# A change to a kernel

A Trainium2 kernel in raw Bass. Each change is traced through the code before it is run; then its result is given, and at the end why.

## The inputs

From the reference program:

~~~python
D_MODEL = 1024
BATCH = 1
SEQ = 512
DEPTH = 1
MIX_WIDTH = D_MODEL
HEAD_DIM = 64
NSA_HEADS = 8
NSA_KV_GROUPS = 2
HEADS_PER_GROUP = NSA_HEADS // NSA_KV_GROUPS
NSA_WIDTH = NSA_HEADS * HEAD_DIM
KV_WIDTH = NSA_KV_GROUPS * HEAD_DIM
CONV_WIDTH = MIX_WIDTH - NSA_WIDTH
CONV_GROUPS = CONV_WIDTH // HEAD_DIM
CONV_K = 3
CMP_STRIDE = 16
CMP_BLOCK = 2 * CMP_STRIDE
CMP_HIDDEN = 128
SLC_BLOCK = 64
SLC_TOPK = 8
WINDOW = 256
Q_BLOCK = 64
FORCE_BONUS = 1.0e4
N_BUCKETS = 32
MAX_DISTANCE = 128
MEM_HEADS = 4
MEM_HEAD_DIM = 64
MEM_WIDTH = MEM_HEADS * MEM_HEAD_DIM
MEM_LEN = 256
FFN_HIDDEN = -(-8 * D_MODEL // (3 * 256)) * 256
RMS_EPS = 1e-6
NEG_INF = -1e30
IN_SIZES = (NSA_WIDTH,) + (KV_WIDTH,) * 6 + (3 * NSA_HEADS,) + (CONV_WIDTH,) * 3
IN_WIDTH = sum(IN_SIZES)
IN_SPLITS = tuple(int(s) for s in np.cumsum(IN_SIZES)[:-1])
CHUNK = 64
LEFT_CHUNKS = 8
A_HEADS = 8
A_HEAD_DIM = 64
A_WIDTH = A_HEADS * A_HEAD_DIM
REL_CLIP = 128
B_HEADS = 4
B_HEAD_DIM = 128
def setup_inputs(seed=0):
    out = dict(first_inputs(seed))
    for name, value in second_inputs(seed + 1).items():
        if name != "x":
            out[name + "_2"] = value
    return out
def setup_inputs(seed=0):
    import zlib
    import numpy as np
    out = dict(_drawn_inputs(seed))
    spreads = {}
    factors = {'b_ada_2': 6.157,
     'norm1_g_2': 8.0,
     'conv_w_2': 4.907,
     'conv_b_2': 64.0,
     'b_igate_2': 64.0,
     'b_fgate_2': 5.329,
     'rel_bias_2': 8.0,
     'mlstm_norm_g_2': 22.005,
     'norm2_g_2': 8.0,
     'final_g_2': 7.875}
    for name, (base, spread) in spreads.items():
        noise = np.random.default_rng([zlib.crc32(name.encode()), seed]).standard_normal(out[name].shape)
        drawn = base * np.exp(spread * noise) if base else spread * noise
        out[name] = __import__('jax').numpy.asarray(drawn.astype(out[name].dtype))
    for name, factor in factors.items():
        out[name] = (out[name] * factor).astype(out[name].dtype)
    return out
~~~

## The kernel

This version passes the check below. Parts that the changes do not touch are left out, as marked.

~~~python
from contextlib import ExitStack
import math
import numpy as np
import concourse.bass as bass
from concourse import mybir
F32 = mybir.dt.float32
F32R = mybir.dt.float32r
U32 = mybir.dt.uint32
ALU = mybir.AluOpType
ACT = mybir.ActivationFunctionType
AX = mybir.AxisListType
P = 128
T = 512
NT = T // P
D = 1024
KD = D // P
NH, HD = 8, 64
# ... lines 18 to 59 left out
N_SMALL = small_columns()
C_ID, C_ONE, C_IOTA, C_SEL, C_TRI, C_ROW = 0, 128, 256, 384, 896, 1024
# ... lines 62 to 96 left out
    out.append(tile_k(i["w_out"][0]))
# ... lines 98 to 162 left out
def build(nc, weights, x_in, mem_in, smalls_in, consts_in, sel_in, win_in, cmp_in, band_in, out):
    ctx = ExitStack()
    with ctx:
        def sb(name, shape, dt=F32):
            return ctx.enter_context(nc.sbuf_tensor(name, shape, dt))
        def sem(name):
            return ctx.enter_context(nc.semaphore(name))
# ... lines 170 to 177 left out
        small = sb("small", [P, N_SMALL])
# ... lines 179 to 200 left out
        prob = at(0, 4, T)
        probT = at(2048, 2, T)
        least = at(3072, 96)
        total = at(3168, 96)
# ... lines 205 to 210 left out
        bias_sel = at(17472, NH, T)
        bias_win = at(21568, NH, 384)
        bias_cmp = at(24640, NH, NT, 32)
# ... lines 214 to 226 left out
        q_split = split("late_queries_split", h_base, 0, NH, 2 * P)
# ... lines 228 to 249 left out
        bias_band = at(17920, NH, T)
# ... lines 251 to 304 left out
        bank = [ctx.enter_context(nc.psum_tensor(f"bank{n}", [P, T], F32)) for n in range(6)]
# ... lines 306 to 310 left out
        ident = const[:, C_ID:C_ID + P]
        ones = const[:, C_ONE:C_ONE + P]
        iota = const[:, C_IOTA:C_IOTA + P]
        rowmask = const[:, C_ROW:C_ROW + 1]
# ... lines 315 to 320 stand in the diff
        rcol_done = sem("token_columns_done")
        rcol_ready = sem("token_columns_ready")
        ff_silu = sem("ff_silu")
# ... lines 324 to 349 left out
        dve_chain = sem("dve_chain")
# ... lines 351 to 355 left out
        logits_ready = sem("logits_ready")
        qk_done = sem("qk_done")
        prob_ready = sem("prob_ready")
        prob_turned = sem("prob_turned")
        probT_ready = sem("probT_ready")
        pv_done = sem("pv_done")
        head_out = sem("head_group_out")
        cmp_logits = sem("cmp_logits")
        cmp_shifted = sem("cmp_shifted")
        cmp_prob = sem("cmp_prob")
# ... lines 366 to 457 left out
        first, takers, bank_of, tile_of, tiles_ = {}, "", [], [], 0
# ... lines 459 to 464 left out
        assert tiles_ == KINDS.count("S")
# ... lines 466 to 500 left out
        U_WIN, U_SEL, U_MEM, U_BAND = 0, 32, 64, 80
        G_WIN, G_CMP, G_SEL, G_MEM, G_BAND, GROUPS = 0, 4, 8, 12, 16, 20
        S_BANK = (0, 1, 6, 7)
        def nsa_unit(i):
            return i // NH, (i % NH) // 2 + 4 * (i % 2)
        def win_blocks(i):
            return min(i // NH + 1, 3)
        def causal_blocks(i):
            return i // NH + 1
# ... lines 510 to 612 left out
        def _(pool):
            flat_biases = [b.rearrange("p a b -> p (a b)")[:, n:n + D] for b in (bias_win, bias_sel)
                           for n in range(0, NH * b.shape[2], D)]
# ... lines 616 to 620 left out
            def add_square(idx, k):
# ... lines 622 to 631 left out
                nc.gpsimd.tensor_tensor(sum_, before, sq[:, n % 2, :], ALU.add).then_inc(sq_summed, 1)
            half = [slice(g * HD, (g + 1) * HD) for g in range(2)]
            def attention_parts():
                pool.wait_ge(logits_ready, U_WIN + 18)
# ... lines 636 to 639 left out
                for n in range(NH):
# ... lines 641 to 647 left out
            def memory_squares():
                pool.wait_ge(mem_loaded, 16)
                nc.gpsimd.tensor_tensor(mem_acc, memT[:, 0, :], memT[:, 0, :], ALU.mult).then_inc(mem_squared, 1)
                for k in range(1, KD):
# ... lines 652 to 654 left out
                    last = nc.gpsimd.tensor_tensor(mem_acc, mem_acc, mem_sq, ALU.add)
                    last.then_inc(mem_squared if k < KD - 1 else sq_ready, 1)
            def add_chunks(n, y):
                pool.wait_ge(y_scaled, len(BY_POOL) * (n + 1))
                pool.wait_ge(rstd_for_pool, n + 1)
                for i, k in enumerate(BY_POOL):
                    nc.gpsimd.tensor_tensor(y[:, k, :], y[:, k, :], rstd[:, :], ALU.mult).then_inc(y_multiplied, 1)
                    pool.wait_ge(y_multiplied, len(BY_POOL) * n + i + 1)
                    nc.gpsimd.tensor_tensor(xT[:, k, :], xT[:, k, :], y[:, k, :], ALU.add).then_inc(y_added, 1)
            count = 0
            for n, kind in enumerate(KINDS):
                if kind != "S":
                    continue
# ... lines 668 to 671 left out
                if count == tile_of[first["w_out"]] + 2:
                    attention_parts()
# ... lines 674 to 678 left out
                for idx, name in POOLED.items():
                    for k in range(1, KD - 1):
                        if tile_of[first[name] + k] + 2 == count:
                            add_square(idx, k)
                if count == tile_of[first["ffn"] + 1] + 1:
                    add_chunks(0, yT)
                if count == tile_of[first["cv2"] + 1] + 1:
# ... lines 686 to 709 left out
        @block.scalar
        def _(act_e):
            a = nc.scalar
            def link(ins, n=[0]):
# ... lines 714 to 723 stand in the diff
                if n >= 2:
                    act_e.wait_ge(sq_summed, n - 1)
                a.activation(sq[:, n % 2, 0:free], src(k), ACT.Square).then_inc(sq_ready, 1)
            def root(idx, width, free=T):
# ... lines 728 to 730 left out
                link(a.activation(rms[:, 0:free], bank[7][:, 0:free], ACT.Ln, bias=eps[:, 0:1], scale=1.0 / width))
                if idx in ADDS:
                    a.activation(bank[6][:, :], rms[:, :], ACT.Exp, scale=-0.5).then_inc(rstd_ready, 1)
                    if idx in SHARED:
                        a.activation(rstd[:, :], rms[:, :], ACT.Exp, scale=-0.5).then_inc(rstd_for_pool, 1)
                    return
                a.activation(rstd[:, 0:free], rms[:, 0:free], ACT.Exp, scale=-0.5).then_inc(rstd_ready, 1)
# ... lines 738 to 755 left out
            def high(name, k, dst, free=T, shift=None):
                n = split_base[name] + k
                act_e.wait_ge(full_ready, full_base[name] + k + 1)
                if shift is not None:
                    a.activation(dst, whole(n)[:, 0:free], ACT.Identity, bias=shift(k)).then_inc(high_ready, 1)
                    return
                a.activation(dst, whole(n)[:, 0:free], ACT.Copy).then_inc(high_ready, 1)
            def raw_high(idx, k, gain):
                a.activation(h_split[:, 0, k, :], xT[:, k, :], ACT.Copy, scale=gain(k)).then_inc(high_ready, 1)
# ... lines 765 to 767 left out
            split_tiles = [n for n, kind in enumerate(KINDS) if kind == "S"]
            w_count = [0]
            def weight_high(j, ahead=1):
                upto = tile_of[j] + 1
                if ahead and upto < len(split_tiles) and split_tiles[upto] <= split_tiles[upto - 1] + 4:
                    upto += 1
                cast_upto(upto)
            def cast_upto(upto):
                while w_count[0] < min(upto, len(split_tiles)):
                    s = w_count[0]
                    w_count[0] += 1
                    n = split_tiles[s]
                    act_e.wait_ge(tile_loaded[n % RING], 16 * (n // RING + 1))
                    if s - 2 in last_job:
                        act_e.wait_ge(proj_done, last_job[s - 2] + 1)
                    elif s >= 2:
                        act_e.wait_ge(w_used, s - 1)
                    a.activation(w_split[:, s % 2, 0, :], ring[:, n % RING, :], ACT.Copy).then_inc(w_high, 1)
            def take(j, dst, func=ACT.Copy, scale=1.0, m=P, n=T, bias=0.0):
                weight_high(j)
                act_e.wait_ge(proj_done, j + 1)
                return a.activation(dst, bank[bank_of[j]][0:m, 0:n], func, scale=scale, bias=bias).then_inc(evac_act, 1)
            def take_whole(n, dst):
                weight_high(first[WHOLE[n]])
                act_e.wait_ge(whole_scaled, n + 1)
                a.activation(dst, bank[2][:, :], ACT.Identity, bias=whole_bias[:, n:n + 1]).then_inc(evac_act, 1)
            def exponential(u0, i, blocks, col):
                u, w = u0 + i, P * blocks(i)
                act_e.wait_ge(logits_ready, u + 1)
                a.activation(prob[:, u % 4, 0:w], prob[:, u % 4, 0:w], ACT.Exp, scale=-1.0,
                             bias=least[:, col(i):col(i) + 1],
                             accum_out=total[:, col(i):col(i) + 1]).then_inc(prob_ready, 1)
            def softmax(u0, units, blocks, col, after=None, begun=0):
                for pair in range(units // 2 + 1):
                    for half in range(2):
                        i = 2 * pair + half
                        if begun <= i < units:
                            exponential(u0, i, blocks, col)
                        i -= 2
                        if i >= 0:
                            u, w = u0 + i, P * blocks(i)
                            act_e.wait_ge(prob_turned, u + 1)
                            if u >= 2:
                                act_e.wait_ge(pv_done, u - 1)
                            a.activation(probT[:, u % 2, 0:w], bank[2 + u % 2][:, 0:w],
                                         ACT.Copy).then_inc(probT_ready, 1)
                    if after:
                        after(pair)
# ... lines 816 to 822 stand in the diff
                square(0, k, lambda k: xT[:, k, :])
                if k == 4:
                    weight_high(first["qk"] + 1, ahead=0)
            root(0, D)
            act_e.dma_start(bias_sel, sel_in.rearrange("p (a b) -> p a b", a=NH)).then_inc(bias_loaded, 16)
            act_e.dma_start(bias_win, win_in.rearrange("p (a b) -> p a b", a=NH)).then_inc(bias_loaded, 16)
            act_e.dma_start(bias_cmp, cmp_in.rearrange("p (a b c) -> p a b c", a=NH, b=NT)).then_inc(bias_loaded, 16)
            for k in range(8):
                weight_high(first["qk"] + k)
            j = first["conv"]
            for k in range(5):
                weight_high(j + k)
            act_e.wait_ge(cmp_zeroed, 1)
            for kv in range(2):
# ... lines 837 to 840 left out
                if kv == 0:
                    a.activation(hid[:, :, 0:NCMP], hidden_[:, 0:2], ACT.Gelu_apprx_tanh,
                                 bias=pe_sum[:, 0:1]).then_inc(cmp_gelu, 1)
                else:
                    a.activation(hid_four[:, :, :, 0:NCMP], hidden_[:, 0:2].unsqueeze(2).to_broadcast([P, 2, 4, NCMP]),
                                 ACT.Gelu_apprx_tanh, bias=pe_sum[:, 1:2]).then_inc(cmp_gelu, 1)
            weight_high(j + 5)
# ... lines 848 to 855 left out
            for k in range(6, 12):
                weight_high(j + k)
# ... lines 858 to 864 left out
            weight_high(j, ahead=0)
# ... lines 866 to 868 left out
            win_col = lambda i: i // NH * NH + nsa_unit(i)[1]
            for i in range(2):
                exponential(U_WIN, i, win_blocks, win_col)
            act_e.wait_ge(rcol_ready, 1)
            for t in range(NT):
                take(j + t, vtok[:, t, :], n=408, scale=rcol[:, t:t + 1])
            act_e.wait_ge(*taken(j + 3))
            a.activation(gsig, vtok[:, :, 384:408], ACT.Exp, scale=-1.0).then_inc(gates_exp, 1)
            def beside_window(pair):
                if pair == 2:
                    act_e.dma_start(memT, mem_in.rearrange("k p m -> p k m")).then_inc(mem_loaded, 16)
                    weight_high(first["w_out"])
# ... lines 881 to 887 stand in the diff
                if t >= 2:
# ... lines 889 to 894 stand in the diff
                a.activation(sq[:, 0, :], o_tok[:, t, :], ACT.Square,
                             accum_out=o_mean[:, 0, t:t + 1]).then_inc(o_square, 1)
            def beside_selected(pair):
                if pair % 3 == 0 and pair // 3 - 1 in range(4):
# ... lines 899 to 906 stand in the diff
            act_e.wait_ge(o_square, NT)
            link(a.activation(o_mean[:, 1, :], o_mean[:, 0, :], ACT.Ln, bias=eps[:, 0:1], scale=1.0 / 512))
            a.activation(o_mean[:, 1, :], o_mean[:, 1, :], ACT.Exp, scale=-0.5).then_inc(o_rms, 1)
            for c in range(4):
                act_e.wait_ge(o_turned, c + 1)
                a.activation(merged[:, 0, c, :], bank[(6, 7, 2, 3)[c]][:, :], ACT.Copy,
                             scale=sm("gn_nsa", c)).then_inc(o_high, 1)
            def memory_highs(k):
# ... lines 915 to 921 stand in the diff
            take_and_norm(3, "w_out", yT, between=memory_highs)
            for k in range(2):
                take(first["mk"] + k, mk[:, k, :], n=NM)
            weight_high(first["mv"], ahead=0)
# ... lines 926 to 932 left out
            cast_upto(tile_of[first["mq"]] + 1)
# ... lines 934 to 937 left out
            weight_high(first["mq"])
# ... lines 939 to 943 left out
            weight_high(first["mo"])
            softmax(U_MEM, 16, lambda i: 2, lambda i: i)
            highs("om", om_split)
            def scale_for_pool(idx, y, gain, k):
                if k in BY_POOL:
                    act_e.wait_ge(sq_ready, norm_base[idx] + k + 1)
                    a.activation(y[:, k, :], y[:, k, :], ACT.Copy, scale=sm(gain, k)).then_inc(y_scaled, 1)
            def after_output(k):
                scale_for_pool(5, yT, "norm3", k)
                if k == KD - 1:
                    weight_high(first["ffn"] + 1)
# ... lines 955 to 961 left out
            cast_upto(tile_of[first["ffn"] + 1] + 2)
            for m in range(KF):
                j = first["ffn"] + 2 * m
                weight_high(j)
                act_e.wait_ge(*taken(j))
                a.activation(ff_gate[:, m % 2, :], ff_gate[:, m % 2, :], ACT.Silu).then_inc(ff_silu, 1)
                weight_high(j + 1)
# ... lines 969 to 977 left out
            act_e.dma_start(bias_band, band_in.rearrange("p (a b) -> p a b", a=NH)).then_inc(band_loaded, 16)
            weight_high(first["cv2"] + 1)
            norm(8, lambda k: xT[:, k, :], D, ready=lambda k: chunk_added(7, k))
            highs(8, h_split, shift=lambda k: mod[:, k:k + 1])
            def conv2_silu(k):
                act_e.wait_ge(conv2_acc, k + 1)
                a.activation(cv2[:, k, :], conv_acc[:, k % 2, :], ACT.Silu,
                             bias=sm("conv_b2", k)).then_inc(conv2_ready, 1)
# ... lines 986 to 992 left out
            take(first["if"], row_i, ACT.Identity, m=BH, bias=sm("b_if", 0, 1, BH))
            cast_upto(tile_of[first["vb"]])
# ... lines 995 to 998 left out
            for t in range(NT):
                j = first["vb"] + t
                weight_high(j)
# ... lines 1002 to 1004 left out
            cast_upto(tile_of[first["vb"]] + 3)
            act_e.wait_ge(f_row, 1)
            link(a.activation(row_a, row_f, ACT.Abs))
            link(a.activation(row_a, row_a, ACT.Exp, scale=-1.0))
            a.activation(row_a, row_a, ACT.Ln, bias=eps[0:BH, 1:2]).then_inc(rows_ln, 1)
            for t in range(NT):
                take(first["va"] + t, va[:, t, :])
                if t == 0:
                    act_e.wait_ge(rows_m, 1)
                    a.activation(row_f, row_f, ACT.Exp, scale=-1.0).then_inc(rows_exp, 1)
# ... lines 1015 to 1020 left out
            def head_inverse(h):
                mean, inverse = den[:, 4 * h:4 * h + 4], den[:, 16 + 4 * h:20 + 4 * h]
                act_e.wait_ge(hb_sq, h + 1)
                link(a.activation(inverse, mean, ACT.Ln, bias=eps[:, 0:1], scale=1.0 / P))
                a.activation(inverse, inverse, ACT.Exp, scale=-0.5).then_inc(hb_inverse, 1)
            def decay(i):
# ... lines 1027 to 1032 left out
                last = a.activation(wdec[:, i % 2, 0:P], wdiag[:, i % 2, :], ACT.Exp, scale=-1.0, bias=b_s)
                if w > P:
                    last = a.activation(wdec[:, i % 2, P:w], mrow[h % 2][:, (s + 1) * P:T], ACT.Exp,
                                        scale=-1.0, bias=b_s)
# ... lines 1037 to 1066 left out
            for i in range(2):
                exponential(U_BAND, i, causal_blocks, lambda i: i)
            take(first["qk2"] + 7, qk2[:, 7, :])
            weight_high(first["branch"])
            softmax(U_BAND, 32, causal_blocks, lambda i: i, begun=2)
            weight_high(first["branch"] + 2, ahead=0)
            highs("ya", ya_split)
            for m in range(KD):
                j = first["branch"] + 4 * m
                for g in range(2):
                    jg = j + g
                    weight_high(jg)
# ... lines 1079 to 1083 left out
            weight_high(first["w_out2"], ahead=0)
            high("y2", KD - 1, y2_split[:, 0, KD - 1, :])
            log_exp_table()
            for k in range(KD):
                weight_high(first["w_out2"] + k)
                if k == KD - 1:
                    weight_high(first["pq"] + 1)
# ... lines 1091 to 1140 left out
            for e in range(NE):
# ... lines 1142 to 1145 left out
                if e == FIRST_SPREAD - 3:
                    act_e.wait_ge(best_ready, 1)
                    a.activation(expd, expd, ACT.Exp).then_inc(best_exp, 1)
# ... lines 1149 to 1175 left out
        def _(dve):
            v = nc.vector
            chain = [0]
            def link(ins):
                chain[0] += 1
                ins.then_inc(dve_chain, 1)
                dve.wait_ge(dve_chain, chain[0])
            v.memset(rms[:, :], 0.0).then_inc(zeroed, 1)
            v.memset(eps[:, 0:1], EPS).then_inc(dve_chain, 1)
# ... lines 1185 to 1191 stand in the diff
                make(k, whole(n)[:, 0:free]).then_inc(full_ready, 1)
            def low(name, k, dst, free=T, shift=None):
                n = split_base[name] + k
                dve.wait_ge(high_ready, n + 1)
                if shift is not None:
                    v.scalar_tensor_tensor(out=dst(1), in0=whole(n)[:, 0:free], scalar=shift(k), in1=dst(0),
                                           op0=ALU.add, op1=ALU.subtract).then_inc(low_ready, 1)
# ... lines 1199 to 1206 left out
            def norm(idx, src, dst, gain, free=T, shift=None, add=False):
# ... lines 1208 to 1214 left out
                for k in range(NORMS[idx]):
                    one = v.scalar_tensor_tensor(out=src(k) if add else dst(k), in0=src(k), scalar=gain(k),
                                                 in1=rstd[:, 0:free], op0=ALU.mult, op1=ALU.mult)
                    if add:
                        link(one)
                        v.tensor_tensor(dst(k), dst(k), src(k), ALU.add).then_inc(normed, 1)
                    else:
                        one.then_inc(normed, 1)
            def times_gain(tile_, gain, done):
                dve.wait_ge(tile_loaded[tile_ % RING], 16 * (tile_ // RING + 1))
                by_chunk = lambda w: w.rearrange("p (k m) -> p k m", k=KD)
                v.tensor_tensor(by_chunk(whole_weight), by_chunk(ring[:, tile_ % RING, :]),
                                gain.unsqueeze(2).to_broadcast([P, KD, P]), ALU.mult).then_inc(done, 1)
# ... lines 1228 to 1240 left out
            def scaled(j, dst, scale=1.0):
                dve.wait_ge(proj_done, j + 1)
                v.scalar_tensor_tensor(out=dst, in0=bank[bank_of[j]][:, :], scalar=scale, in1=rstd[:, :],
                                       op0=ALU.mult, op1=ALU.mult).then_inc(evac_dve, 1)
            def add_output(idx, y, gain, banks):
                mine = [k for k in range(KD) if not (idx in SHARED and k in BY_POOL)]
                dve.wait_ge(rstd_ready, idx + 1)
                for i, k in enumerate(mine):
# ... lines 1249 to 1253 left out
                    v.tensor_tensor(xT[:, k, :], xT[:, k, :], product_, ALU.add).then_inc(
# ... lines 1255 to 1260 left out
            def leave(group, heads, col, where, gate=None, adds=None, scaled=False):
                o = bank[4 + group % 2][:, 0:heads * HD].rearrange("p (h d) -> p h d", h=heads)
                by = rrec[:, col:col + heads]
                if not scaled:
                    link(v.reciprocal(by, total[:, col:col + heads]))
                if scaled:
                    dve.wait_ge(head_out, group)
                    by = rgate[:, col:col + heads]
                elif gate is not None:
                    by = rgate[:, col:col + heads]
                    link(v.tensor_tensor(by, rrec[:, col:col + heads], gate, ALU.mult))
                by = by.unsqueeze(2).to_broadcast([P, heads, HD])
                if adds is None:
                    v.tensor_tensor(where, o, by, ALU.mult).then_inc(head_out, 1)
                    return
                part = sq[:, 1, 0:heads * HD].rearrange("p (h d) -> p h d", h=heads)
# ... lines 1277 to 1300 stand in the diff
                    if after:
                        after(pair)
            def pair_tokens(j, kv):
                dve.wait_ge(proj_done, j + 1)
# ... lines 1305 to 1314 left out
                                  [P, 8, 16, 2])).then_inc(cmp_pe_ready, 1)
            v.memset(kcmp_diag, 0.0)
            v.memset(hid_four, 0.0)
            v.memset(vcmp_diag, 0.0).then_inc(cmp_zeroed, 1)
# ... lines 1319 to 1324 stand in the diff
                else:
                    scaled(first["qk"] + k, qk[:, k, :], QS if k < 4 else 1.0)
            dve.wait_ge(rcol_done, 1)
            v.tensor_copy(rcol[:, :], bank[7][:, 0:NT]).then_inc(rcol_ready, 1)
            for j in range(4):
# ... lines 1330 to 1336 left out
                for k in range(1, 3):
                    link(v.scalar_tensor_tensor(out=y[:, k:T], in0=cx[:, 0:T - k], scalar=sm("conv_w", 4 * k + j),
                                                in1=y[:, k:T], op0=ALU.mult, op1=ALU.add))
                v.tensor_tensor(cc, cb, y, ALU.mult).then_inc(conv_ready, 1)
            dve.wait_ge(bias_negated, NEGATED)
            def sel_bias(i):
                t, h = nsa_unit(i)
                return bias_sel[:, h, 384 - P * t:T]
            def win_bias(i):
                t, h = nsa_unit(i)
                return bias_win[:, h, max(256 - P * t, 0):384]
            def o_heads(t):
                return o_tok[:, t, :].rearrange("p (h d) -> p h d", h=NH)
            def window_out(t):
                if t == 0:
                    dve.wait_ge(gates_exp, 1)
                    link(v.tensor_scalar(gsig, gsig, 1.0, None, ALU.add))
                    link(v.reciprocal(gsig, gsig))
                    link(v.tensor_scalar(gsig[:, 0, 0:24:3], gsig[:, 0, 0:24:3], rowmask, None, ALU.mult))
                leave(G_WIN + t, NH, NH * t, o_heads(t), gate=gsig[:, t, 2:24:3])
# ... lines 1357 to 1366 left out
            def attention_parts(pair):
                if pair == 11:
                    keys_in_other_half()
# ... lines 1370 to 1390 stand in the diff
            for t in range(NT):
                dve.wait_ge(cmp_valued, t + 1)
                leave(G_CMP + t, NH, 64 + NH * t, o_heads(t), adds=G_WIN + t, scaled=True)
            def selected_out(t):
                leave(G_SEL + t, NH, 32 + NH * t, o_heads(t), gate=gsig[:, t, 1:24:3], adds=G_CMP + t)
# ... lines 1396 to 1398 left out
            def split_conv(pair):
                k, step = divmod(pair - 2, 3)
                if pair == 2:
                    dve.wait_ge(rstd_ready, 2)
                if k in range(4) and step == 0:
# ... lines 1404 to 1410 stand in the diff
                v.tensor_scalar(o_tok[:, t, :], o_tok[:, t, :], o_mean[:, 1, t:t + 1], None,
                                ALU.mult).then_inc(o_normed, 1)
            for c in range(4):
# ... lines 1414 to 1421 left out
            attend(U_MEM, 16, MH, lambda i: 2, None, lambda i: i,
# ... lines 1423 to 1433 left out
            def ada_tile(c):
# ... lines 1435 to 1443 left out
                else:
                    dve.wait_ge(ada_used, c)
                    ins = v.scalar_tensor_tensor(out=sums, in0=w, scalar=condT[:, c % KD:c % KD + 1], in1=sums,
                                                 op0=ALU.mult, op1=ALU.add)
# ... lines 1448 to 1465 left out
            v.tensor_tensor(mod[:, :], bank[6][:, 0:48], sm("b_ada", 0, 48), ALU.add).then_inc(mod_ready, 1)
            dve.wait_ge(mod_ready, 1)
            link(v.scalar_tensor_tensor(out=gmod[:, 0:8], in0=mod[:, 8:16], scalar=1.0, in1=sm("norm1_2", 0, 8),
                                        op0=ALU.add, op1=ALU.mult))
            link(v.scalar_tensor_tensor(out=gmod[:, 8:16], in0=mod[:, 32:40], scalar=1.0, in1=sm("norm2_2", 0, 8),
                                        op0=ALU.add, op1=ALU.mult))
# ... lines 1472 to 1480 left out
            for k in range(8):
# ... lines 1482 to 1487 left out
                for d in range(1, 4):
                    one = v.scalar_tensor_tensor(out=y[:, d:T], in0=u[:, 0:T - d],
                                                 scalar=sm("conv_w2", 8 * (3 - d) + k), in1=y[:, d:T],
                                                 op0=ALU.mult, op1=ALU.add)
# ... lines 1492 to 1497 left out
            v.tensor_scalar(row_f, row_f, sm("b_if", 1, 1, BH), None, ALU.add).then_inc(f_row, 1)
# ... lines 1499 to 1501 left out
            link(v.tensor_tensor_scan(row_a, row_b, row_f, 0.0, ALU.add, ALU.add))
            link(v.tensor_tensor(row_b, row_i, row_a, ALU.subtract))
            link(v.tensor_tensor_scan(row_i, row_b, row_b, 0.0, ALU.max, ALU.max))
            v.tensor_tensor(row_f, row_a, row_i, ALU.add).then_inc(rows_m, 1)
            dve.wait_ge(cols_out, 1)
            scale = P ** -0.5
            dve.wait_ge(conv2_ready, 8)
            def head_square(h):
# ... lines 1510 to 1512 left out
                v.tensor_reduce(den[:, 4 * h:4 * h + 4], head_sq, AX.X, ALU.add).then_inc(hb_sq, 1)
# ... lines 1514 to 1518 left out
            for i in range(BH * NT + 1):
                if i < BH * NT:
# ... lines 1521 to 1525 left out
                    v.tensor_tensor(wdiag[:, i % 2, :], mrow[h % 2][:, s * P:(s + 1) * P],
                                    const[:, C_TRI:C_TRI + P], ALU.add).then_inc(diag_ready, 1)
# ... lines 1528 to 1585 left out
            for k in range(8):
                j = first["w_out2"] + k
                dve.wait_ge(proj_done, j + 1)
                v.scalar_tensor_tensor(out=xT[:, k, :], in0=bank[bank_of[j]][:, :], scalar=mod[:, 16 + k:17 + k],
                                       in1=xT[:, k, :], op0=ALU.mult, op1=ALU.add).then_inc(evac_dve, 1)
# ... lines 1591 to 1720 left out
            def axpy(j):
# ... lines 1722 to 1728 left out
                v.scalar_tensor_tensor(out=wide[:, :], in0=rows_, scalar=coef[:, j:j + 1], in1=wide[:, :],
                                       op0=ALU.mult, op1=ALU.add).then_inc(gather_used, 1)
# ... lines 1731 to 1765 left out
            for k in range(KD):
                dve.wait_ge(peer_turned, k + 1)
                v.scalar_tensor_tensor(out=xT[:, k, :], in0=bank[2 + k % 2][:, :], scalar=mod[:, 40 + k:41 + k],
                                       in1=xT[:, k, :], op0=ALU.mult, op1=ALU.add).then_inc(x3_ready, 1)
# ... lines 1770 to 1772 left out
        def _(pe):
# ... lines 1774 to 1800 left out
            def keep_busy(count, b=5):
                for n in range(count):
                    mm(bank[b][:, :], ones, const[:, 0:T], start=True, stop=True)
# ... lines 1804 to 1873 left out
            def token_major(x, n, tiles=NT, per=2, before=None):
                width = D // per
                j = job[0]
                job[0] += tiles
                for q in range(KD // per):
# ... lines 1879 to 1881 left out
                    for t in range(tiles):
                        if q == 0:
                            bank_free(j + t)
                        for c in range(per):
                            k = q * per + c
# ... lines 1887 to 1893 left out
            def score(u, w, q, k, last=True):
                if u >= 4:
                    pe.wait_ge(logits_ready, u - 3)
                ins = mm(bank[S_BANK[u % 4]][:, 0:w], q, k, start=True, stop=last)
                if last:
                    ins.then_inc(qk_done, 1)
            def score_rest(u, w, q, k):
                mm(bank[S_BANK[u % 4]][:, 0:w], q, k, start=False, stop=True).then_inc(qk_done, 1)
            def attend(u0, g0, units, per, q, k, blocks, head, vals, before_turn=None, begun=0, busy=(0, 0),
                       after_turn=None, rest=lambda i: None):
                def scores(pair):
                    both = [i for i in (2 * pair, 2 * pair + 1) if i >= begun]
                    for i in both:
                        score(u0 + i, P * blocks(i), q(i), k(i), last=rest(i) is None)
                    for i in both:
                        if rest(i):
                            score_rest(u0 + i, P * blocks(i), *rest(i))
                def turn_prob(i):
                    u = u0 + i
                    pe.wait_ge(prob_ready, u + 1)
                    if u >= 2:
                        pe.wait_ge(probT_ready, u - 1)
                    for c in range(blocks(i)):
                        last = nc.tensor.transpose(bank[2 + u % 2][:, c * P:(c + 1) * P],
                                                   prob[:, u % 4, c * P:(c + 1) * P], ident)
                    last.then_inc(prob_turned, 1)
                def values(i):
                    u, g, h = u0 + i, g0 + i // per, head(i)
                    pe.wait_ge(probT_ready, u + 1)
                    if i % per == 0 and g >= 2:
                        pe.wait_ge(head_out, g - 1)
                    for c in range(blocks(i)):
                        last = mm(bank[4 + g % 2][:, h * HD:(h + 1) * HD], probT[:, u % 2, c * P:(c + 1) * P],
                                  vals(i, c), start=(c == 0), stop=(c == blocks(i) - 1))
                    last.then_inc(pv_done, 1)
                for pair in range(units // 2 + 2):
                    if pair == 1 and after_turn:
                        before_turn()
                        turn_prob(0)
                        turn_prob(1)
                        keep_busy(1)
                        after_turn()
                    if pair < units // 2:
                        scores(pair)
                    if pair == 1 and before_turn and not after_turn:
                        before_turn()
                    for half in range(2):
                        if pair >= 2:
                            values(2 * (pair - 2) + half)
                        if (2 if after_turn else 1) <= pair <= units // 2:
                            turn_prob(2 * (pair - 1) + half)
                    if pair < 2:
                        keep_busy(busy[pair], (3, 5)[pair])
            def turn_chosen(t):
                pe.wait_ge(chosen_ready, t + 1)
                for n in range(3):
                    last = nc.tensor.transpose(bank[2 + t][:, n * P:(n + 1) * P],
                                               chosen[:, 1 + t, n * P:(n + 1) * P], ident)
                last.then_inc(chosen_turned, 1)
            def turn(count, src, free, base):
                for c in range(count):
                    if c >= 2:
                        pe.wait_ge(free, base + c - 1)
                    for t in range(NT):
                        last = nc.tensor.transpose(bank[2 + c % 2][:, t * P:(t + 1) * P],
# ... lines 1959 to 1969 stand in the diff
                return ready
            dense(1, h_split, ready=split_and_sum(0))
            square_sum(0, KD - 1)
# ... lines 1973 to 1975 left out
            for t in range(NT):
                last = mm(bank[7][:, t:t + 1], rstd[:, t * P:(t + 1) * P], ident[:, 0:1], start=True, stop=True)
# ... lines 1978 to 2001 left out
            def nsa_head(i):
                return nsa_unit(i)[1]
            def nsa_q(i):
                t, h = nsa_unit(i)
                g = h // 4
                return qk[g * HD:(g + 1) * HD, h % 4, t * P:(t + 1) * P]
            def nsa_k(i, branch, lo):
                t, h = nsa_unit(i)
                g = h // 4
                return qk[g * HD:(g + 1) * HD, 6 + branch, lo * P:(t + 1) * P]
            def selected_q(i):
                t, h = nsa_unit(i)
                return q_split[:, h, (t - 2) * P:(t - 1) * P] if t >= 2 else nsa_q(i)
            def selected_k(i):
                t, h = nsa_unit(i)
                if t < 2:
                    return nsa_k(i, 0, 0)
                if i == 2 * NH:
                    pe.wait_ge(q_low, NH)
                    pe.wait_ge(k_copied, 2)
                    pe.wait_ge(k_lowered, 2)
                return k_twice[:, h // 4, 0:(t + 1) * P]
            def selected_rest(i):
                t, h = nsa_unit(i)
# ... lines 2026 to 2028 left out
            def nsa_v(i, branch, c):
                g = nsa_unit(i)[1] // 4
                a0 = 256 * branch + g * HD
                return vtok[:, c, a0:a0 + HD]
            def first_near(i):
                return max(i // NH - 2, 0)
            def sum_conv(q):
                if q == 3:
                    pe.wait_ge(*taken(first["conv"] + 11))
                    for i in range(2):
                        score(U_WIN + i, P * win_blocks(i), nsa_q(i), nsa_k(i, 1, first_near(i)))
# ... lines 2040 to 2045 left out
            token_major(h_split, 408, before=sum_conv)
            pe.wait_ge(rstd_ready, 2)
            attend(U_WIN, G_WIN, 32, NH, nsa_q, lambda i: nsa_k(i, 1, first_near(i)), win_blocks, nsa_head,
                   lambda i, c: nsa_v(i, 1, first_near(i) + c),
# ... lines 2050 to 2081 stand in the diff
                        if c == 0:
                            pe.wait_ge(o_normed, t + 1)
                        if c == 1:
                            pe.wait_ge(rstd_ready, 3)
                        last = nc.tensor.transpose(bank[(6, 7, 2, 3)[c]][:, t * P:(t + 1) * P],
                                                   o_tok[:, t, c * P:(c + 1) * P], ident)
# ... lines 2088 to 2091 left out
            pe.wait_ge(logits_ready, U_MEM)
# ... lines 2093 to 2119 left out
            token_major(m_split, NM, tiles=2, per=4)
# ... lines 2121 to 2125 left out
            attend(U_MEM, G_MEM, 16, MH,
                   lambda i: mq[(i % 2) * HD:(i % 2 + 1) * HD, (i % MH) // 2, (i // MH) * P:(i // MH + 1) * P],
                   lambda i: mk[(i % 2) * HD:(i % 2 + 1) * HD, (i % MH) // 2, :], lambda i: 2,
                   lambda i: i % MH, lambda i, c: mv[:, c, (i % MH) * HD:(i % MH + 1) * HD], busy=(2, 2))
# ... lines 2130 to 2140 left out
            keep_busy(3)
# ... lines 2142 to 2274 left out
            attend(U_BAND, G_BAND, 32, NH, band_q, band_k, causal_blocks, lambda i: i % NH,
                   lambda i, c: va[:, c, (i % NH) * HD:(i % NH + 1) * HD],
                   before_turn=lambda: pe.wait_ge(full_ready, full_base["yb"] + 4), begun=2, busy=(0, 1),
# ... lines 2278 to 2408 left out
~~~

## The check

Each version is built for the chip and then run in the instruction-level simulator with its race detector on. The run must end, and the outputs must be finite and agree with the reference within bounds. A version can fail by a data race, a semaphore race, a deadlock, NaN or inf, wrong values, a read of memory that it has not written, or a refusal by the build. The simulator fills memory that was never written with NaN and refuses most reads of bytes that still belong to an earlier tile. The race detector takes semaphore waits and drains, with what follows from them, as order. Queue order serves between TensorE's matmuls and transposes, except in the row-tile case below; on another engine it does not order a compute instruction's write after an earlier compute instruction's read, whatever the distance. It also counts as data races, when nothing orders them, two engines on one PSUM bank and 32-partition quadrant, reads included; two matmuls from different row tiles of one tiling mode into one bank and quadrant; and two Pool instructions in which different Q7 cores both read or both write the same 16 partitions, the cores being counted from each operand's start partition. A wait on an engine's compute instruction covers its earlier compute instructions. Most reads of SBUF or PSUM bytes last written under another tensor's name are refused, padding included.

## Change 1, to the kernel above

~~~diff
--- before.py
+++ after.py
@@ -315,6 +315,7 @@
         def sm(name, k=0, n=1, rows=P):
             a = SMALL[name][0] + k
             return small[0:rows, a:a + n]
+        smalls_in_sem = sem("small_vectors_loaded")
         consts_in_sem = sem("consts_loaded")
         zeroed = sem("rms_zeroed_at_first")
         x_loaded = [sem(f"x_loaded{k}") for k in range(KD)]
@@ -714,10 +715,10 @@
                 n[0] += 1
                 ins.then_inc(act_chain, 1)
                 act_e.wait_ge(act_chain, n[0])
-            act_e.dma_start(small[:, :], smalls_in).then_inc(consts_in_sem, 16)
+            act_e.dma_start(small[:, :], smalls_in).then_inc(smalls_in_sem, 16)
             for k in range(0, KD, 2):
                 act_e.dma_start(xT[:, k, :], x_in[k]).then_inc(x_loaded[k], 16)
-                if k == 0:
+                if k == 2:
                     act_e.dma_start(const[:, :], consts_in).then_inc(consts_in_sem, 16)
             def square(idx, k, src, free=T):
                 n = norm_base[idx] + k
@@ -816,7 +817,7 @@
             log_exp_table()
             weight_high(first["qk"], ahead=0)
             act_e.wait_ge(eps_set, 1)
-            act_e.wait_ge(consts_in_sem, 32)
+            act_e.wait_ge(smalls_in_sem, 16)
             for k in range(KD):
                 act_e.wait_ge(x_loaded[k], 16)
                 raw_high(0, k, lambda k: sm("norm0", k))
@@ -881,7 +882,8 @@
             softmax(U_WIN, 32, win_blocks, win_col, after=beside_window, begun=2)
             for t in range(NT):
                 act_e.wait_ge(cmp_shifted, t + 1)
-                a.activation(prob[:, t, 0:256], prob[:, t, 0:256], ACT.Exp, scale=-1.0).then_inc(cmp_prob, 1)
+                a.activation(prob[:, t, 256:512], prob[:, t, 256:512], ACT.Exp, scale=-1.0).then_inc(cmp_prob, 1)
+            sel_col = lambda i: 32 + i // NH * NH + nsa_unit(i)[1]
             for t in range(NT):
                 act_e.wait_ge(cmp_turned, 1 + t)
                 act_e.wait_ge(pv_done, U_SEL)
@@ -889,6 +891,9 @@
                     act_e.wait_ge(cmp_valued, t - 1)
                 a.activation(probT[:, t % 2, 0:256], bank[2 + t % 2][:, 0:256],
                              ACT.Copy).then_inc(cmp_turned_out, 1)
+                if t in (1, 2):
+                    exponential(U_SEL, 2 * t - 2, causal_blocks, sel_col)
+                    exponential(U_SEL, 2 * t - 1, causal_blocks, sel_col)
             def square_rows(t):
                 act_e.wait_ge(head_out, G_SEL + t + 1)
                 wait(act_e, o_square, t)
@@ -899,8 +904,7 @@
                     high(1, pair // 3 - 1, conv_split[:, pair // 3 - 1, 1, :])
                 if pair % 4 == 0 and pair >= 8:
                     square_rows(pair // 4 - 2)
-            softmax(U_SEL, 32, causal_blocks, lambda i: 32 + i // NH * NH + nsa_unit(i)[1],
-                    after=beside_selected)
+            softmax(U_SEL, 32, causal_blocks, sel_col, begun=4, after=beside_selected)
             root(2, D, NM)
             for t in range(3, NT):
                 square_rows(t)
@@ -915,7 +919,7 @@
                 if k == KD - 1:
                     weight_high(first["mk"] + 1, ahead=0)
                 if k < 2:
-                    weight_high(first["w_out"] + k + 1)
+                    cast_upto(tile_of[first["w_out"]] + 4)
                     for c in range(4 * k, 4 * k + 4):
                         high(2, c, m_split[:, 0, c, :], NM)
             cast_upto(tile_of[first["w_out"]] + 3)
@@ -1185,7 +1189,7 @@
             chain[0] += 1
             dve.wait_ge(dve_chain, 1)
             v.memset(eps[:, 1:2], 1.0).then_inc(eps_set, 1)
-            dve.wait_ge(consts_in_sem, 32)
+            dve.wait_ge(smalls_in_sem, 16)
             def value(name, k, make, free=T):
                 n = split_base[name] + k
                 wait(dve, low_ready, n - 1)
@@ -1277,24 +1281,25 @@
                 link(v.tensor_tensor(part, o, by, ALU.mult))
                 dve.wait_ge(head_out, adds + 1)
                 v.tensor_tensor(where, where, part, ALU.add).then_inc(head_out, 1)
-            def attend(u0, units, per, blocks, bias, col, done, after=None):
+            def logits(u0, i, blocks, bias, col):
+                u, w = u0 + i, P * blocks(i)
+                dve.wait_ge(qk_done, u + 1)
+                if u >= 4:
+                    dve.wait_ge(prob_turned, u - 3)
+                x, s = prob[:, u % 4, 0:w], bank[S_BANK[u % 4]][:, 0:w]
+                if bias is None:
+                    v.tensor_scalar(x, s, 0.0, 3.0e38, ALU.add, ALU.min,
+                                    accum_out=least[:, col(i):col(i) + 1]).then_inc(logits_ready, 1)
+                else:
+                    v.tensor_tensor_reduce(x, s, bias(i), 1.0, 3.0e38, ALU.add, ALU.min,
+                                           least[:, col(i):col(i) + 1]).then_inc(logits_ready, 1)
+            def attend(u0, units, per, blocks, bias, col, done, after=None, begun=0, last=None):
                 for pair in range(units // 2 + 3):
                     for i in (2 * pair, 2 * pair + 1):
-                        if i >= units:
-                            continue
-                        u, w = u0 + i, P * blocks(i)
-                        dve.wait_ge(qk_done, u + 1)
-                        if u >= 4:
-                            dve.wait_ge(prob_turned, u - 3)
-                        x, s = prob[:, u % 4, 0:w], bank[S_BANK[u % 4]][:, 0:w]
-                        if bias is None:
-                            v.tensor_scalar(x, s, 0.0, 3.0e38, ALU.add, ALU.min,
-                                            accum_out=least[:, col(i):col(i) + 1]).then_inc(logits_ready, 1)
-                        else:
-                            v.tensor_tensor_reduce(x, s, bias(i), 1.0, 3.0e38, ALU.add, ALU.min,
-                                                   least[:, col(i):col(i) + 1]).then_inc(logits_ready, 1)
+                        if begun <= i < units:
+                            logits(u0, i, blocks, bias, col)
                     behind = 2 * (pair - 2)
-                    if behind > 0 and behind % per == 0:
+                    if behind > 0 and behind % per == 0 and (last is None or behind <= last):
                         n = behind // per - 1
                         dve.wait_ge(pv_done, u0 + (n + 1) * per)
                         done(n)
@@ -1319,6 +1324,7 @@
             for k in range(KD):
                 raw_low(0, k, lambda k: sm("norm0", k))
             late_rstd(0)
+            dve.wait_ge(consts_in_sem, 16)
             for k in range(8):
                 if k in (4, 5):
                     pair_tokens(first["qk"] + k, k - 4)
@@ -1370,21 +1376,27 @@
                 if 12 <= pair < 16:
                     query_low(2 * pair - 24)
                     query_low(2 * pair - 23)
+            sel_col = lambda i: 32 + i // NH * NH + nsa_unit(i)[1]
             attend(U_WIN, 32, NH, win_blocks, win_bias, lambda i: i // NH * NH + nsa_unit(i)[1], window_out,
-                   after=attention_parts)
+                   after=attention_parts, last=3 * NH)
+            dve.wait_ge(prob_turned, U_SEL)
             for t in range(NT):
                 dve.wait_ge(cmp_logits, t + 1)
-                x = prob[:, t, 0:256].rearrange("p (h n) -> p h n", h=NH)
+                x = prob[:, t, 256:512].rearrange("p (h n) -> p h n", h=NH)
                 low_ = least[:, 64 + NH * t:64 + NH * t + NH]
-                link(v.tensor_tensor(x, bank[S_BANK[t]][:, 0:256].rearrange("p (h n) -> p h n", h=NH),
+                link(v.tensor_tensor(x, bank[S_BANK[t]][:, 256:512].rearrange("p (h n) -> p h n", h=NH),
                                      bias_cmp[:, :, t, :], ALU.add))
                 link(v.tensor_reduce(low_, x, AX.X, ALU.min))
                 v.tensor_tensor(x, x, low_.unsqueeze(2).to_broadcast([P, NH, 32]),
                                 ALU.subtract).then_inc(cmp_shifted, 1)
-            for t in range(NT):
-                dve.wait_ge(cmp_prob, t + 1)
-                link(v.tensor_reduce(total[:, 64 + NH * t:64 + NH * t + NH],
-                                     prob[:, t, 0:256].rearrange("p (h n) -> p h n", h=NH), AX.X, ALU.add))
+            dve.wait_ge(pv_done, U_SEL)
+            window_out(NT - 1)
+            for i in range(4):
+                logits(U_SEL, i, causal_blocks, sel_bias, sel_col)
+            for t in (0, 2):
+                dve.wait_ge(cmp_prob, t + 2)
+                link(v.tensor_reduce(total[:, 64 + NH * t:64 + NH * t + 2 * NH].rearrange("p (t h) -> p t h", t=2),
+                                     prob[:, t:t + 2, 256:512].rearrange("p t (h n) -> p t h n", h=NH), AX.X, ALU.add))
             link(v.reciprocal(rrec[:, 64:96], total[:, 64:96]))
             link(v.tensor_tensor(rgate[:, 64:96].rearrange("p (t h) -> p t h", t=NT),
                                  rrec[:, 64:96].rearrange("p (t h) -> p t h", t=NT), gsig[:, :, 0:24:3], ALU.mult))
@@ -1404,7 +1416,7 @@
                     value(1, k, conv_value)
                 if k in range(4) and step == 2:
                     low(1, k, lambda part: conv_split[:, k, 1 + part, :])
-            attend(U_SEL, 32, NH, causal_blocks, sel_bias, lambda i: 32 + i // NH * NH + nsa_unit(i)[1], selected_out,
+            attend(U_SEL, 32, NH, causal_blocks, sel_bias, sel_col, selected_out, begun=4,
                    after=split_conv)
             dve.wait_ge(o_rms, 1)
             for t in range(NT):
@@ -1959,11 +1971,13 @@
                                                    src[:, t, c * P:(c + 1) * P], ident)
                     last.then_inc(turned, 1)
             pe.wait_ge(zeroed, 1)
-            for n in range(8):
+            for n in range(6):
                 mm(bank[5][:, :], rms[:, 0:P], rms[:, :], start=True, stop=True)
-            pe.wait_ge(consts_in_sem, 32)
             def split_and_sum(idx):
                 def ready(k):
+                    if k == 1:
+                        pe.wait_ge(smalls_in_sem, 16)
+                        pe.wait_ge(consts_in_sem, 16)
                     if k:
                         square_sum(idx, k - 1)
                     pe.wait_ge(low_ready, split_base[idx] + k + 1)
@@ -2050,32 +2064,38 @@
                    before_turn=lambda: pe.wait_ge(*taken(first["vtok"] + 3)), begun=2, busy=(0, 2))
             pe.wait_ge(logits_ready, U_SEL)
             for t in range(NT):
-                by_group = bank[S_BANK[t]][:, 0:256].rearrange("p (g h n) -> p h g n", g=2, h=4)
+                by_group = bank[S_BANK[t]][:, 256:512].rearrange("p (g h n) -> p h g n", g=2, h=4)
                 for h in range(4):
                     last = mm(by_group[:, h], qk[:, h, t * P:(t + 1) * P], kcmp_diag, start=True, stop=True)
                 last.then_inc(cmp_logits, 1)
             def cmp_values(t):
                 pe.wait_ge(cmp_turned_out, 1 + t)
+                if t >= 2:
+                    pe.wait_ge(logits_ready, U_SEL + 1)
+                    keep_busy(4 - t, 0)
                 pe.wait_ge(head_out, G_CMP + t - 1)
                 for g in range(2):
                     last = mm(bank[4 + t % 2][:, g * 256:(g + 1) * 256], probT[:, t % 2, g * P:(g + 1) * P],
                               vcmp_diag[:, g].rearrange("p a b -> p (a b)"), start=True, stop=True)
                 last.then_inc(cmp_valued, 1)
             pe.wait_ge(probT_ready, U_SEL)
-            keep_busy(4, 3)
+            keep_busy(2, 3)
+            for i in range(4):
+                pe.wait_ge(cmp_shifted, i + 1)
+                score(U_SEL + i, P * causal_blocks(i), selected_q(i), selected_k(i))
             for t in range(NT):
                 pe.wait_ge(cmp_prob, t + 1)
                 if t >= 2:
                     pe.wait_ge(cmp_turned_out, t - 1)
                 for g in range(2):
-                    last = nc.tensor.transpose(bank[2 + t % 2][:, g * P:(g + 1) * P], prob[:, t, g * P:(g + 1) * P], ident)
+                    last = nc.tensor.transpose(bank[2 + t % 2][:, g * P:(g + 1) * P], prob[:, t, 256 + g * P:256 + (g + 1) * P], ident)
                 last.then_inc(cmp_turned, 1)
                 if t:
                     cmp_values(t - 1)
             cmp_values(NT - 1)
             pe.wait_ge(cmp_shifted, NT)
             attend(U_SEL, G_SEL, 32, NH, selected_q, selected_k, causal_blocks, nsa_head,
-                   lambda i, c: nsa_v(i, 0, c), busy=(4, 0), rest=selected_rest)
+                   lambda i, c: nsa_v(i, 0, c), begun=4, rest=selected_rest)
             def turn_merged():
                 for c in range(4):
                     for t in range(NT):
~~~

### Trace

1. Hunks in order.
- New semaphore `smalls_in_sem`; `small` increments it, `const` moves to `k == 2` on `consts_in_sem`.
- ScalarE waits `smalls_in_sem` 16 instead of `consts_in_sem` 32.
- ScalarE compressed Exp moves to `prob[:, t, 256:512]`; four selected `exponential` calls (u = 32..35) move into the cmp copy loop; `softmax(U_SEL, begun=4)`.
- `memory_highs` uses `cast_upto(tile_of[first["w_out"]] + 4)`.
- VectorE waits `smalls_in_sem`; `logits` is split out; `attend` gains `begun`, `last`; `consts_in_sem` 16 after `late_rstd(0)`.
- VectorE window `attend` stops at `last=24`; cmp uses columns 256:512 of `prob` and of banks 0, 1, 6, 7; `window_out(3)` and four `logits` come after; totals are reduced in pairs.
- TensorE: 6 warm-ups, constant waits move to `ready(1)`; cmp scores go to columns 256:512; four early `score` calls; `keep_busy(4 - t, 0)` in `cmp_values`; `attend(begun=4)`.

2. Constants. TensorE reads `ones` in `square_sum`, first called at k = 1, directly after the two new waits. VectorE reads `iota`, `rowmask`, `C_TRI` after its new wait, as far as printed. ScalarE's printed operands are `sm(...)` and `eps`. Each semaphore now carries one DMA, so 16 means landed. Uses of `const` in the left-out lines cannot be checked.

3. `cast_upto(tile + 4)` casts s up to tile + 3, one past the `+ 3` call before `take_and_norm`. It waits for `proj_done` of tile + 1's last job or for `w_used`. That job needs a free bank and casts already issued. `take_and_norm`, `bank_free` and `last_job` are left out, so no cycle can be shown.

4. Cmp scores on TensorE follow `pe.wait_ge(logits_ready, U_SEL)` = 32, so all window reads of banks 0, 1, 6, 7 are done. Each matmul has `start=True, stop=True` and writes 64 columns within 256:512. VectorE reads exactly those columns after `cmp_logits` t + 1, and tile t lies in its own bank.

5. VectorE write of `prob[:, t, 256:512]`. Window units 28..31 have 3 blocks, columns 0:384, so they overlap 256:384. The old cover was `pv_done` 32 in `done(3)`, which is now skipped because behind = 32 > 24. The new `dve.wait_ge(prob_turned, U_SEL)` covers the transposes of u = 31 and, through `prob_ready`, the Exps. The `after(pair)` call still runs for every pair.

6. Early scores. u = 32..35, i = 0..3, t = 0, w = 128, banks 0, 1, 6, 7, columns 0:128. Is VectorE still reading that bank? `pe.wait_ge(cmp_shifted, i + 1)` follows the add that reads `bank[S_BANK[i]]`, chained by `link`. `logits_ready` 29..32 is already met. The `start=True` clears bits only, and the cmp data have been consumed. `qk_done` becomes 33..36, matching `u + 1`.

7. `window_out(3)` reads bank 5 (group 3) after `pv_done` 32 and raises `head_out` to 4. `keep_busy(2, 3)` writes bank 3 after `probT_ready` 32. `cmp_values(0)` waits `head_out` 3 and writes bank 4, last read by group 2. `cmp_values(1)` waits 4 and writes bank 5. Counts keep their order because `window_out(3)` still precedes `leave(G_CMP)`.

8. Early `logits` write `prob[:, 0..3, 0:128]` while ScalarE and TensorE use columns 256:512 of the same slots, which are disjoint SBUF bytes. `prob_turned` 29..32 is met. `least` columns are 32 + {0, 4, 1, 5}, and `total` columns are the same. Window group 3 reads `total[:, 24:32]`, cmp uses 64:96. The paired reduce waits `cmp_prob` 2, then 4: out [P, 2, 8] at 64:80 and 80:96, input [P, 2, 8, 32], which together fill 64:96.

9. Deadlock? VectorE order: four shifts, `window_out(3)`, logits 32..35, totals, `leave` 4..7. ScalarE: Exp ×4, copy 0, copy 1, exponentials 32, 33 (`logits_ready` 33, 34), copy 2 (`cmp_turned` 3, `cmp_valued` 1), exponentials 34, 35, copy 3. TensorE: scores, turn 0, turn 1, values 0, turn 2 (`cmp_turned_out` 1), values 1, turn 3, values 2 (`head_out` 5 needs `cmp_valued` 1), values 3. Every wait is raised by something earlier in another stream that does not depend back.

10. `keep_busy(4 - t, 0)` writes all of bank 0, twice at t = 2 and once at t = 3. Bank 0 holds score 32, read by `logits(32)`, which raises `logits_ready` to 33 = `U_SEL + 1`. The wait closes it. The next use is `score(36)`, same queue, which waits 33. Bank 1 is untouched. `ones` and `const[:, 0:T]` are loaded by then.

11. Selected `attend` on TensorE, `begun=4`. Pair 0 issues nothing (`keep_busy(0)`). Pair 1 runs `turn_prob(0)`, u = 32, writing bank 2 after `prob_ready` 33 and `probT_ready` 31. The last reader of bank 2 is copy t = 2, of bank 3 copy t = 3; `cmp_values(3)` waited `cmp_turned_out` 4 earlier on this queue. Both are covered. Pair 2 scores u = 36, 37 then `values(0)`, with g = 8 waiting `head_out` 7.

12. ScalarE `probT` write in the selected softmax. With `begun=4`, pair 0 and pair 1 issue no exponential; pair 1 copies u = 32 into `probT[:, 0, 0:128]` after `prob_turned` 33 and `pv_done` 31. The last reader of slot 0 is `cmp_values(2)`, of slot 1 `cmp_values(3)`. `prob_turned` 33 is a TensorE transpose issued after both, and a wait on it covers the engine's earlier compute instructions. ScalarE's own earlier writes to the slot precede those matmuls through `cmp_turned_out`.

13. VectorE selected logits u = 36.. write slot 0, columns 0:128 for t = 0, up to 0:384 from i = 16. They wait `prob_turned` 33, later than all cmp transposes on TensorE. The earlier VectorE reduce reads are `link`ed. In VectorE pairs 0 and 1 only `split_conv` runs, and it acts from pair 2 with `rstd_ready` 2. ScalarE's `beside_selected` acts from pair 3 (`high(1, 0)`), against `value(1, 0)` at VectorE pair 2. `low` at pair 4 needs ScalarE pair 3, which needs logits 38, 39 from VectorE pair 3, as before.

14. Remaining risk: does the early selected work read something made later? `selected_q`/`selected_k` for t = 0 are plain `qk` slices. `sel_bias` reads `bias_sel[:, h, 384:512]`, behind `bias_negated`. For t ≥ 2 the scores go through `q_split` and `selected_rest`, whose lines are left out. The early scores use `last=True`; `selected_rest` for t < 2 is not printed, while `q_split` holds only two tiles, consistent with no rest at t = 0.

15. The cmp `leave` calls read banks 4, 5 behind `cmp_valued`, unchanged. `sq[:, 1]` as `part` is unchanged, and `window_out` has `adds=None`. The `gsig` reads in `window_out(3)` and the later `rgate` product are reads only; `rrec[:, 24:32]` is `link`ed.

16. Weighing. No fault follows from the printed lines. The riskiest new accesses are the VectorE write to `prob[:, t, 256:512]`, closed by `dve.wait_ge(prob_turned, U_SEL)`, and the bank 0 filler, closed by `pe.wait_ge(logits_ready, U_SEL + 1)`. The unseen parts are `const` readers on ScalarE and Pool and the `+ 4` cast. The version should pass.

Verdict before the run: it passes the check (chance of passing: 77 in 100).

### Result

The version passed the check. It also gave the right result on a Trainium2 chip.

## Why change 1 passed

A near version failed with a data race:

~~~text
PsumBankConflict: PSUM bank conflict (core 0): PE WRITE(bank0) and the earlier DVE READ(bank0) both use PSUM bank 0, partitions 0-31, and nothing orders them: the earlier instruction is DVE instruction #150 and engine PE is only synchronized with DVE instructions through #147.
Prior Instruction I-7787 : DVE TensorTensor wait:S[cmp_logits]>=1 out=[dt.float32@arena_set+256:[[28400, 128], [1, 256]]] in=[dt.float32@bank0_set+256:[[512, 128], [1, 256]], dt.float32@arena_set+24640:[[28400, 128], [128, 8], [1, 32]]] op=AluOpType.add  update:S[dve_chain]++1
[cut]
~~~

From that version to this one:

~~~diff
--- before.py
+++ after.py
@@ -2069,6 +2069,4 @@
                     last = mm(by_group[:, h], qk[:, h, t * P:(t + 1) * P], kcmp_diag, start=True, stop=True)
                 last.then_inc(cmp_logits, 1)
-            for i in range(4):
-                score(U_SEL + i, P * causal_blocks(i), selected_q(i), selected_k(i))
             def cmp_values(t):
                 pe.wait_ge(cmp_turned_out, 1 + t)
@@ -2082,5 +2080,8 @@
                 last.then_inc(cmp_valued, 1)
             pe.wait_ge(probT_ready, U_SEL)
-            keep_busy(3, 3)
+            keep_busy(2, 3)
+            for i in range(4):
+                pe.wait_ge(cmp_shifted, i + 1)
+                score(U_SEL + i, P * causal_blocks(i), selected_q(i), selected_k(i))
             for t in range(NT):
                 pe.wait_ge(cmp_prob, t + 1)
~~~

The riskiest new access is the four early `score(U_SEL + i, ...)` matmuls. They write columns 0:128 of `bank[S_BANK[i]]`, the same banks 0, 1, 6, 7 whose columns 256:512 VectorE reads in the add with `bias_cmp[:, :, t, :]`. Disjoint columns give no protection. The Trainium skill, "PSUM — Partial Sum Buffer", states that two engines on one bank and quadrant collide even at different addresses, and the check counts this as a race.

The line that keeps it right is `pe.wait_ge(cmp_shifted, i + 1)`. `cmp_shifted` is raised by the subtract that follows, through two `link` waits, the add that reads that bank.

The near version issued the scores directly after the compressed matmuls without that wait. Its message names the reader: I-7787, waiting on `cmp_logits>=1` and reading `bank0_set+256`, which is the add for t = 0. TensorE was synchronized only through DVE #147, the reader being #150. The TensorE write is cut from the message; by the code it is the score for u = 32: 32 % 4 = 0 selects bank 0, and the later printed writes to bank 0 (the filler in `cmp_values`, then the score for u = 36) stand behind `logits_ready` 33, which VectorE raises after that add. The wait inside `score`, `logits_ready` 29, points at earlier window work. Before the change the same scores stood behind `pe.wait_ge(cmp_shifted, NT)`.

The trace in hindsight. Step 6 decided it: it asked whether VectorE still read the bank and closed the question with `pe.wait_ge(cmp_shifted, i + 1)`, the line the near version lacked. Steps 5 and 10 closed the `prob[:, t, 256:512]` write and the bank 0 filler. Step 13 understates one width: `causal_blocks` is 4 from i = 24, so the selected logits reach columns 0:512, not only 0:384; the `prob_turned` waits cover these columns as well. Steps 2, 3 and 14 rested on left-out lines (`const` readers, `bank_free` and `last_job`, `selected_rest`); step 14 inferred that t = 0 has no rest matmul. The pass settles these for the checker: no unordered `const` read, no cycle from the `+ 4` cast, correct values from the early scores.

To carry over. When a matmul is moved earlier into a PSUM bank that another engine reads, find a wait on that engine's last read of the bank and quadrant; using different columns of the bank does not replace it.
